# A change to a kernel

A Trainium2 kernel in Tile. Each change is traced through the code before it is run; then its result is given, and at the end why.

## The inputs

From the reference program:

~~~python
D_MODEL = 1024
BATCH = 1
SEQ = 256
DEPTH = 1
D_MIX = D_MODEL
D_ATT = D_MIX // 2
ATT_HEAD_DIM = 64
ATT_HEADS = D_ATT // ATT_HEAD_DIM
D_MLSTM = D_MIX - D_ATT
MLSTM_HEADS = 4
MLSTM_HEAD_DIM = D_MLSTM // MLSTM_HEADS
IN_WIDTH = 3 * D_ATT + 4 * D_MLSTM + 2 * MLSTM_HEADS
MOBA_BLOCK = 256
MOBA_TOPK = 3
MOBA_Q_CHUNK = 32
ROPE_THETA = 10000.0
MLSTM_CHUNK = 128
CONV_WIDTH = 4
N_GROUPS = 4
EXPERTS_PER_GROUP = 8
N_EXPERTS = N_GROUPS * EXPERTS_PER_GROUP
TOP_K_EXPERTS = 2
D_EXPERT = 512
MOE_BLOCK_ROWS = 256
NORM_EPS = 1e-6
NEG_INF = -1e30
kernel_name = "hymba_moba_mlstm_hmoe_layer"
_drawn_inputs = setup_inputs
def setup_inputs(seed: int = 0) -> dict:
    key = jax.random.key(seed)
    ks = jax.random.split(key, 24)
    def nrm(k, shape, scale):
        return jax.random.normal(k, shape, jnp.float32) * scale
    x = nrm(ks[0], (BATCH, SEQ, D_MODEL), 1.0)
    c = nrm(ks[1], (BATCH, D_MODEL), 1.0)
    positions = (jnp.arange(SEQ, dtype=jnp.int32)[None, :]
                 + jax.random.randint(ks[2], (BATCH, 1), 0, 1024, dtype=jnp.int32))
    w_ada = nrm(ks[3], (DEPTH, D_MODEL, 6 * D_MODEL), 0.5 * D_MODEL ** -0.5)
    b_ada = nrm(ks[4], (DEPTH, 6 * D_MODEL), 0.02)
    norm1_g = 1.0 + nrm(ks[5], (DEPTH, D_MODEL), 0.02)
    w_in = nrm(ks[6], (DEPTH, D_MODEL, IN_WIDTH), D_MODEL ** -0.5)
    b_gate = jnp.concatenate([
        nrm(ks[7], (DEPTH, MLSTM_HEADS), 0.1),
        jnp.linspace(3.0, 6.0, MLSTM_HEADS, dtype=jnp.float32)[None, :]
        + nrm(ks[8], (DEPTH, MLSTM_HEADS), 0.1)], axis=-1)
    conv_w = nrm(ks[9], (DEPTH, CONV_WIDTH, 2 * D_MLSTM), CONV_WIDTH ** -0.5)
    conv_b = nrm(ks[10], (DEPTH, 2 * D_MLSTM), 0.02)
    attn_out_g = 1.0 + nrm(ks[11], (DEPTH, D_ATT), 0.02)
    mlstm_out_g = 1.0 + nrm(ks[12], (DEPTH, D_MLSTM), 0.02)
    w_out = nrm(ks[13], (DEPTH, D_MIX, D_MODEL), D_MIX ** -0.5)
    norm2_g = 1.0 + nrm(ks[14], (DEPTH, D_MODEL), 0.02)
    w_rg = nrm(ks[15], (DEPTH, D_MODEL, N_GROUPS), D_MODEL ** -0.5)
    b_rg = nrm(ks[16], (DEPTH, N_GROUPS), 0.01)
    w_re = nrm(ks[17], (DEPTH, D_MODEL, N_EXPERTS), D_MODEL ** -0.5)
    b_re = nrm(ks[18], (DEPTH, N_EXPERTS), 0.01)
    w1 = nrm(ks[19], (DEPTH, N_EXPERTS, D_MODEL, D_EXPERT), D_MODEL ** -0.5)
    w3 = nrm(ks[20], (DEPTH, N_EXPERTS, D_MODEL, D_EXPERT), D_MODEL ** -0.5)
    w2 = nrm(ks[21], (DEPTH, N_EXPERTS, D_EXPERT, D_MODEL), D_EXPERT ** -0.5)
    norm_f_g = 1.0 + nrm(ks[22], (D_MODEL,), 0.02)
    return {"x": x, "c": c, "positions": positions, "w_ada": w_ada, "b_ada": b_ada,
            "norm1_g": norm1_g, "w_in": w_in, "b_gate": b_gate, "conv_w": conv_w,
            "conv_b": conv_b, "attn_out_g": attn_out_g, "mlstm_out_g": mlstm_out_g,
            "w_out": w_out, "norm2_g": norm2_g, "w_rg": w_rg, "b_rg": b_rg,
            "w_re": w_re, "b_re": b_re, "w1": w1, "w3": w3, "w2": w2, "norm_f_g": norm_f_g}
def setup_inputs(seed=0):
    import zlib
    import numpy as np
    out = dict(_drawn_inputs(seed))
    spreads = {}
    factors = {'norm1_g': 8.0,
     'conv_b': 26.945,
     'attn_out_g': 8.0,
     'mlstm_out_g': 8.0,
     'norm2_g': 5.484,
     'b_rg': 8.0,
     'b_re': 8.0,
     'norm_f_g': 8.139}
    for name, (base, spread) in spreads.items():
        noise = np.random.default_rng([zlib.crc32(name.encode()), seed]).standard_normal(out[name].shape)
        drawn = base * np.exp(spread * noise) if base else spread * noise
        out[name] = jnp.asarray(drawn.astype(out[name].dtype))
    for name, factor in factors.items():
        out[name] = (out[name] * factor).astype(out[name].dtype)
    return out
~~~

## The kernel

This version passes the check below. Parts that the changes do not touch are left out, as marked.

~~~python
import math
from contextlib import ExitStack
import concourse.bass as bass
import concourse.tile as tile
from concourse import mybir
from concourse.bass import ds
from concourse._compat import with_exitstack
F32 = mybir.dt.float32
F32R = mybir.dt.float32r
I32 = mybir.dt.int32
U32 = mybir.dt.uint32
AF = mybir.ActivationFunctionType
OP = mybir.AluOpType
AX = mybir.AxisListType
D = 1024
S = 256
# ... lines 17 to 19 left out
EPS = 1e-6
NEG = -1e30
OVQ = 4
# ... lines 23 to 34 stand in the diff
    tc: tile.TileContext,
    x: bass.AP,
# ... lines 37 to 40 left out
    wout: bass.AP,
    wexp: bass.AP,
# ... lines 43 to 49 stand in the diff
    ps = ctx.enter_context(tc.tile_pool(name="ps", bufs=1, space=bass.MemoryType.PSUM))
    def pacc(name):
        return ps.tile([128, 512], F32, name=name, tag="acc", bufs=4)
    def psm(name):
        return ps.tile([128, 512], F32, name=name, tag="sm", bufs=2)
    def pA(name):
        return ps.tile([128, 512], F32, name=name, tag="A", bufs=1)
    def pY(name):
        return ps.tile([128, 512], F32, name=name, tag="Y", bufs=1)
    def u2(name, shape=(128, 512), dt=F32):
        return wk.tile(list(shape), dt, name=name, tag="u2", bufs=6)
    def small(name, shape, dt=F32):
        return cst.tile(list(shape), dt, name=name)
    colt = small("colt", [128, 556])
    nc.sync.dma_start(colt, colp)
    xt = small("xt", [128, 2, D])
    post = small("post", [128, 2], I32)
    nc.scalar.dma_start(post, pos)
    rowt = colt[:, 480:556]
    c_col = colt[:, 0:8]
    n1g = colt[:, 8:16]
    n2g = colt[:, 16:24]
    gain = colt[:, 24:32]
    convb = colt[:, 32:40]
    convw = colt[:, 40:72].rearrange("p (i c) -> p i c", i=4)
    bada = colt[:, 72:120]
    wgate = colt[:, 120:184].rearrange("p (k n) -> p k n", k=8)
    wr = colt[:, 184:472].rearrange("p (k n) -> p k n", k=8)
# ... lines 78 to 84 stand in the diff
    order = []
    for m in range(4):
# ... lines 87 to 93 stand in the diff
    for e in range(0, NE, 4):
        order += [("e", 3 * (e + i) + j, h) for j in range(2) for h in range(2) for i in range(4)]
        order += [("e", 3 * (e + i) + 2, h) for h in range(2) for i in range(4)]
    chunks = {}
    nissued = [0]
    floating = set()
    def behind(i):
# ... lines 101 to 109 stand in the diff
    live = [0]
    keep = [KEEP]
    def issue():
        kind, j, h = order[nissued[0]][:3]
        part = order[nissued[0]][3:]
        if part == (1,):
            nissued[0] += 1
            behind(nc.sync.dma_start(chunks[kind, j, h][:, 1024:2048], srcs[kind][j, :, h * 2048 + 1024:(h + 1) * 2048]))
# ... lines 118 to 128 left out
        elif nissued[0] == len(order):
            for c, n in LAST:
                for key in order[-4:]:
                    src = srcs["e"][key[1], :, h * 2048:(h + 1) * 2048].rearrange("p (f n) -> p f n", f=4)
# ... lines 133 to 137 left out
    def free(n=1, hold=1):
        live[0] -= n
        keep[0] += hold
        fill()
# ... lines 142 to 144 left out
    def big(name, shape, dt=F32):
        live[0] += 1
        keep[0] -= 1
        assert live[0] <= SLOTS and keep[0] >= 0, (name, live, keep)
        return ringp.tile(list(shape), dt, name=name, tag="w", bufs=SLOTS)
# ... lines 150 to 155 left out
    whb = big("whb", [128, 4, 512], F32R)
    wlb = big("wlb", [128, 4, 512], F32R)
    nsplit = [0]
    parts = {}
    def split_to(n):
        while nsplit[0] < min(n, len(subs)):
            i = nsplit[0]
# ... lines 163 to 169 stand in the diff
                done()
            nsplit[0] += 1
    nused = [0]
    def take(kind, j, k):
        assert subs[nused[0]] == (kind, j, k)
        nused[0] += 1
        split_to(nused[0])
        return parts.pop((kind, j, k))
    def ahead():
        split_to(nused[0] + 3)
    cs = small("cs", [128, 8])
    A.activation(cs, c_col, AF.Silu)
    ident = small("ident", [128, 128])
    G.memset(ident, 0.0)
    G.affine_select(ident, ident, [[-1, 128]], OP.not_equal, 1.0, base=0, channel_multiplier=1)
    ones = small("ones", [128, 128])
    V.memset(ones, 1.0)
    gsel = small("gsel", [128, 8])
# ... lines 188 to 192 left out
    wg32 = misc[:, 1280:1536].rearrange("p (k n) -> p k n", k=8)
# ... lines 194 to 197 left out
    G.affine_select(us, ones, [[1, 128]], OP.is_gt, 0.0, base=0, channel_multiplier=-1)
# ... lines 199 to 203 left out
    G.iota(iot, [[1, CAP]], base=1, channel_multiplier=0, allow_small_or_imprecise_dtypes=True)
    ion32 = iot[:, 0:NE]
    ionf = small("ionf", [128, 8])
    G.iota(ionf, [[1, 8]], base=0, channel_multiplier=0, allow_small_or_imprecise_dtypes=True)
    vaug = wk.tile([128, 2, 4, 130], F32, name="vaug", tag="s4", bufs=2)
    V.memset(vaug[:, :, :, 128:130], 1.0)
    posf = small("posf", [128, 2])
    invf = rowt[:, 44:76]
    rt = u2("rt")
    ang, kq, sh_, ch_ = [rt[:, i * 64:(i + 1) * 64].rearrange("p (t f) -> p t f", t=2) for i in range(4)]
    c1 = 6.28125
# ... lines 215 to 241 stand in the diff
        q = small(name + "_q", [128, n])
        V.tensor_scalar(y.bitcast(I32), v.bitcast(I32), -0.5, 1597463007.0, op0=OP.mult, op1=OP.add)
        for _ in range(3):
            V.tensor_tensor(q, y, y, OP.mult)
            V.scalar_tensor_tensor(q, q, -0.5, v, op0=OP.mult, op1=OP.mult)
            V.scalar_tensor_tensor(y, q, 1.5, y, op0=OP.add, op1=OP.mult)
        return y
    def transpose2(src, kk, p):
        for j in range(2):
            for t in range(2):
                T.transpose(p[:, j * 256 + t * 128:j * 256 + t * 128 + 128],
                            src[:, t, (2 * kk + j) * 128:(2 * kk + j + 1) * 128], ident)
# ... lines 254 to 291 stand in the diff
    def mac1(j, k):
        if k == 0:
# ... lines 294 to 303 stand in the diff
            pend.append((j, nstep[0]))
    pend = []
    nstep = [0]
    def cols(wait=0, last=9):
        while pend and pend[0][1] + wait <= nstep[0] and pend[0][0] <= last:
            j = pend.pop(0)[0]
            ada_cols(j, rada[j])
    todo = [(j, k) for j in range(4, 10) for k in range(8)]
    def mac(n):
        nstep[0] += 1
        cols(CDEL, CLAST)
        for _ in range(n):
            if todo:
                mac1(*todo.pop(0))
    def ada_cols(j, r, pf=psm):
# ... lines 319 to 325 stand in the diff
        w = chunks["a", j, h].rearrange("p (k n) -> p k n", k=8)
# ... lines 327 to 344 stand in the diff
            for g in range(4):
                behind(T.matmul(p[32 * g:32 * g + 32, :], cs[:, 4 * kk + g:4 * kk + g + 1].to_broadcast([128, 32]),
                                wt("a", j, 4 * kk + g), start=kk == 0, stop=kk == 1))
            done()
        r = wk.tile([128, 512], F32, name=f"ada{j}", tag="aa", bufs=3)
        A.activation(r, p, AF.Copy)
        return r
    def ada_bcast(j, r, dst, pf=psm):
        p = pf("gbp")
        T.matmul(p, gsel[:, 0:1].to_broadcast([128, 128]), r, start=True, stop=False)
        for b in range(4):
            T.matmul(p[:, b * 128:(b + 1) * 128], bada[:, 4 * j + b:4 * j + b + 1].to_broadcast([128, 128]), ident,
                     start=False, stop=b == 3)
        A.activation(dst, p, AF.Copy)
    def row_bcast(c, dst, pf=psm):
        p = pf("gbp")
        for b in range(4):
            T.matmul(p[:, b * 128:(b + 1) * 128], c[:, b:b + 1].to_broadcast([128, 128]), ident,
                     start=True, stop=True)
        A.activation(dst, p, AF.Copy)
# ... lines 365 to 405 stand in the diff
        for c in range(4):
            o = p[c // 2][:, (c % 2) * 256:(c % 2 + 1) * 256]
            cc = slice(c * 128, (c + 1) * 128)
            T.matmul(o, wh[:, cc], hh[:, k], start=k == 0 and c % 2 == 0, stop=False)
            T.matmul(o, wh[:, cc], hl[:, k], start=False, stop=False)
            T.matmul(o, wl[:, cc], hh[:, k], start=False, stop=k == 7 and c % 2 == 1)
    pk = [pacc("pk0"), pacc("pk1")]
    pq = [pacc("pq0"), pacc("pq1")]
    pv = [pA("pv0"), pY("pv1")]
    for m in range(3):
        j, h = (m + 1) // 2, (m + 1) % 2
        mod_lo(2 * m)
        mod_lo(2 * m + 1)
# ... lines 419 to 454 stand in the diff
        b = u2("ropeb")
        bv = b.rearrange("p (h c f) -> p h c f", h=8, c=2)
        for c in range(2):
            V.tensor_tensor(bv[:, :, c], src[:, :, 1 - c],
                            sinb[:, t, c][:, None, :].to_broadcast([128, 8, 32]), OP.mult)
# ... lines 460 to 503 stand in the diff
        pf = pA("pf")
        T.matmul(pf[:, 0:4], uu[:, 0:128], nlf[:, 0], start=True, stop=True)
        T.matmul(pf[:, 4:8], ones, nlf[:, 0], start=True, stop=False)
        T.matmul(pf[:, 4:8], uu[:, 0:128], nlf[:, 1], start=False, stop=True)
        V.tensor_copy(nF, pf[:, 0:8].rearrange("p (t n) -> p t n", t=2))
        V.scalar_tensor_tensor(nrc, gt[:, :, 0:4], -1.0, nF, op0=OP.mult, op1=OP.subtract)
        pr = pY("pr")
        T.matmul(pr[0:4, 0:256], nlf[:, 0], uu, start=True, stop=False)
        T.matmul(pr[0:4, 128:256], nlf[:, 1], uu[:, 0:128], start=False, stop=False)
        T.matmul(pr[0:4, 0:128], gt[:, 0, 0:4], ident, start=False, stop=False)
# ... lines 514 to 521 stand in the diff
    pvt = {}
    def attn_s(h):
        p = psm("s_ps")
        b, o = h // 2, 64 * (h % 2)
        for t in range(2):
            T.matmul(p[:, t * 128:t * 128 + 128 * (t + 1)], qT[o:o + 64, b, t * 128:(t + 1) * 128],
                     kT[o:o + 64, b, 0:128 * (t + 1)], start=True, stop=True)
# ... lines 529 to 534 left out
        for t in range(2):
            A.activation(e[:, t * 128:t * 128 + 128 * (t + 1)], p[:, t * 128:t * 128 + 128 * (t + 1)], AF.Exp,
                         scale=0.125, bias=mx[:, h, t:t + 1], accum_out=rs[:, h, t:t + 1])
        att[h] = e
    def attn_t(h):
        e = att[h]
        p = pA("pt_ps")
        for b in range(3):
            T.transpose(p[:, b * 128:(b + 1) * 128], e[:, b * 128:(b + 1) * 128], ident)
        pt = u2("ptT", [128, 384])
        A.activation(pt, p[:, 0:384], AF.Copy)
        att[h] = pt
    def attn_pv(h):
        if h % 4 == 0:
            pvt[0] = pY("pv_ps")
        pt = att.pop(h)
        o = (h % 4) * 64
        p = pvt[0]
        vs = slice(h * 64, h * 64 + 64)
        T.matmul(p[:, o:o + 64], pt[:, 0:128], v_sb[:, 0, vs], start=True, stop=True)
        T.matmul(p[:, 256 + o:256 + o + 64], pt[:, 128:256], v_sb[:, 0, vs], start=True, stop=False)
        T.matmul(p[:, 256 + o:256 + o + 64], pt[:, 256:384], v_sb[:, 1, vs], start=False, stop=True)
# ... lines 557 to 570 stand in the diff
        y = rsqrt(ms.rearrange("p t h -> p (t h)"), "ar")
        V.tensor_tensor(rec, rec, y.rearrange("p (t h) -> p t h", t=2), OP.mult)
# ... lines 573 to 595 stand in the diff
        pm = pA("mb_ps")
        T.matmul(pm[:, 0:256], nsel[:, h], mr, start=True, stop=True)
        e = u2("ee", [128, 384])
        A.activation(e[:, 0:256], pm[:, 0:256], AF.Relu, bias=nrc[:, 0, h:h + 1])
        A.activation(e[:, 256:384], pm[:, 128:256], AF.Relu, bias=nrc[:, 1, h:h + 1])
        A.activation(e, e, AF.Exp, scale=-1.0)
        for b in (0, 2):
            G.affine_select(e[:, b * 128:b * 128 + 128], e[:, b * 128:b * 128 + 128], [[1, 128]], OP.is_ge, 0.0,
                            base=0, channel_multiplier=-1)
        SP[h] = e
    def ml_s(h):
        p = psm("ms_ps")
# ... lines 608 to 667 stand in the diff
        for j in range(2):
# ... lines 669 to 689 stand in the diff
    def ml_pv(h):
        sp = SP.pop(h)
        p = pY("mpv")
        T.matmul(p[:, 0:129], sp[:, 0:128], vaug[:, 0, h, 0:129], start=True, stop=True)
# ... lines 694 to 701 stand in the diff
        ahead()
        for t in range(2):
            tt = slice(t * 128, (t + 1) * 128)
# ... lines 705 to 748 stand in the diff
    def resid(n):
        ns = slice(n * 512, (n + 1) * 512)
        for t in range(2):
            y = u2("oy")
            V.tensor_tensor(y, pout[n][t], g1b[:, ns], OP.mult)
            V.tensor_tensor(xt[:, t, ns], xt[:, t, ns], y, OP.add)
            A.activation(u2("scr"), xt[:, t, ns], AF.Square, accum_out=ss2[:, t, n:n + 1])
    def x1_t(n):
        for kk in range(2 * n, 2 * n + 2):
            p = psm("x1p")
            transpose2(xt, kk, p)
            dst = x1T[:, 2 * kk:2 * kk + 2]
            src = p.rearrange("p (j n) -> p j n", j=2)
# ... lines 762 to 849 left out
    def gather(q, kk):
# ... lines 851 to 855 left out
        for k in range(4 * kk, 4 * kk + 4):
            src = p[:, (k % 4) * 128:(k % 4 + 1) * 128]
# ... lines 858 to 863 left out
    for kk in range(2):
# ... lines 865 to 875 left out
    V.tensor_scalar(w1_, ed, 1.0, None, op0=OP.add)
# ... lines 877 to 882 left out
    V.tensor_tensor(oh2, oh2, w2_[:, :, None].to_broadcast([128, 2, 8]), OP.mult)
    V.tensor_tensor(woh, oh1, oh2, OP.add)
    for t in range(2):
        V.tensor_tensor(wm[:, t].rearrange("p (g e) -> p g e", g=4), goh[:, t][:, :, None].to_broadcast([128, 4, 8]),
                        woh[:, t][:, None, :].to_broadcast([128, 4, 8]), OP.mult)
    wov = small("wov", [128, 2, NE])
    V.scalar_tensor_tensor(wov, posm, float(CAP), wm, op0=OP.is_gt, op1=OP.mult)
    cmax = small("cmax", [128, 1])
# ... lines 891 to 896 stand in the diff
    htb = u2("htb", [128, 2, 256])
    pwb = u2("pwb", [128, 2, 256])
    acc = [None] * 4
    def slotw(q):
        p = psm("pw_ps")
        for t in range(2):
            T.transpose(p[:, t * 128:(t + 1) * 128], gwb[:, q % 2, t], ident)
# ... lines 904 to 926 left out
        py = psm("f2")
# ... lines 928 to 944 left out
    def overflow():
# ... lines 946 to 955 left out
        with tc.If(n > CAP):
# ... lines 957 to 963 left out
            with tc.For_i(0, NE, 1) as ev:
# ... lines 965 to 968 left out
                for f in range(4):
                    p = pA("ov1")
                    for w_ in range(2):
                        for kh in range(2):
                            src = wexp[ds(ev * 3 + kh, 1)].rearrange("o p (k f w n) -> p (o k) f w n",
# ... lines 974 to 981 left out
                    src = wexp[ds(ev * 3 + 2, 1)].rearrange("o p (d f n) -> p (o d) f n", d=2, f=4)
# ... lines 983 to 1041 left out
    for i, (c0, n) in enumerate(cols_[1:]):
# ... lines 1043 to 1047 left out
    def finish(i):
        c0, n = cols_[i]
# ... lines 1050 to 1058 left out
    def scale(i):
        c0, n = cols_[i]
# ... lines 1061 to 1079 left out
    V.scalar_tensor_tensor(rf, tq, 1.5, rf, op0=OP.add, op1=OP.mult)
# ... lines 1081 to 1092 left out
def _layout(x, c, positions, w_ada, b_ada, norm1_g, w_in, b_gate, conv_w, conv_b, attn_out_g, mlstm_out_g,
# ... lines 1094 to 1103 left out
    wr = np.concatenate([a(w_re)[0], a(w_rg)[0]], axis=1)
    cols = [col(a(c)[0]), col(a(norm1_g)[0]), col(a(norm2_g)[0]),
            col(np.concatenate([a(attn_out_g)[0], a(mlstm_out_g)[0]])), col(a(conv_b)[0])]
# ... lines 1107 to 1133 left out
    arrays, args = {}, []
# ... lines 1135 to 1143 left out
~~~

## The check

Each version is built for the chip and then run in the instruction-level simulator with its race detector on. The run must end, and the outputs must be finite and agree with the reference within bounds. A version can fail by a data race, a semaphore race, a deadlock, NaN or inf, wrong values, a read of memory that it has not written, or a refusal by the build. The simulator fills memory that was never written with NaN and refuses most reads of bytes that still belong to an earlier tile. Tile gives a tile its slot at its first write; tiles of one tag take their slots in the order in which the code first writes them, while other ready work may be reordered; a deadlock over slots is found when the kernel is built.

## Change 1, to the kernel above

~~~diff
--- before.py
+++ after.py
@@ -23,12 +23,20 @@
 CDEL = 2
 LAST = [(0, 256), (256, 128), (384, 128)]
 CLAST = 7
-MLS = (0, 1, 2, 3)
-CT = (3, 5)
 PIN = 24
-MACS = (2, 2, 1, 0)
 SLOTS = 20
 KEEP = 8
+class InOrder:
+    def __init__(self, engine, keep):
+        self.engine, self.keep = engine, keep
+    def __getattr__(self, name):
+        f = getattr(self.engine, name)
+        def call(*args, **kw):
+            i = f(*args, **kw)
+            if hasattr(i, "ins"):
+                self.keep(i)
+            return i
+        return call
 @with_exitstack
 def tile_hybrid_layer(
     ctx: ExitStack,
@@ -43,7 +51,8 @@
     out: bass.AP,
 ):
     nc = tc.nc
-    V, A, G, T = nc.vector, nc.scalar, nc.gpsimd, nc.tensor
+    pinned = [False]
+    V, A, G, T = [InOrder(e, lambda i: P(i)) for e in (nc.vector, nc.scalar, nc.gpsimd, nc.tensor)]
     cst = ctx.enter_context(tc.tile_pool(name="cst", bufs=1))
     ringp = ctx.enter_context(tc.tile_pool(name="ring", bufs=1))
     wk = ctx.enter_context(tc.tile_pool(name="wk", bufs=1))
@@ -78,7 +87,7 @@
     nfc = colt[:, 472:480]
     srcs = {"a": wada, "i": win, "o": wout, "e": wexp}
     subs = [("i", j, 2 * m + k) for m in range(4) for j in (1, 0, 2) for k in range(2)]
-    subs += [("i", j, k) for j in (3, 4, 6, 5) for k in range(8)]
+    subs += [("i", j, k) for j in (3, 4, 5, 6) for k in range(8)]
     subs += [("o", j, 4 * h + k) for h in range(2) for j in range(2) for k in range(4)]
     def both(kind, j):
         return [(kind, j, 0), (kind, j, 1)]
@@ -87,7 +96,7 @@
         order += [("a", 2 + m // 2, m % 2)] + [("i", j, (m - 1) // 2, (m - 1) % 2) for j in (0, 2) if m > 1]
         order += [("a", m // 2, m % 2)] + [("i", j, m // 2, m % 2) for j in ((1, 0, 2), (1,), (1,), (1, 0, 2))[m]]
     ah = [("a", j, h) for j in range(4, 10) for h in range(2)]
-    ih = [("i", j, h) for j in (3, 4, 6, 5) for h in range(2)] + [("o", 0, 0), ("o", 1, 0)]
+    ih = [("i", j, h) for j in (3, 4, 5, 6) for h in range(2)] + [("o", 0, 0), ("o", 1, 0)]
     for a_, i_ in zip(ah, ih):
         order += [a_, i_]
     order += ah[len(ih):] + [("o", 0, 1), ("o", 1, 1)] + both("a", 10) + both("a", 11)
@@ -101,9 +110,9 @@
         ins = i.ins
         prev = next((x for x in reversed(nc.cur_bb.bb.instructions)
                      if x is not ins and x.engine == ins.engine and x.name not in floating), None)
-        tc.add_manual_dep(ins, prev.name, mybir.DependencyInfo(mybir.DependencyClass.NoSync,
-                                                               mybir.DependencyReason.DATA), reason="order")
-    pinned = [False]
+        if prev is not None:
+            tc.add_manual_dep(ins, prev.name, mybir.DependencyInfo(mybir.DependencyClass.NoSync,
+                                                                   mybir.DependencyReason.DATA), reason="order")
     def P(i):
         if pinned[0]:
             behind(i)
@@ -163,7 +172,7 @@
             kind, j, k = subs[i]
             hi, lo = whb[:, i % 4], wlb[:, i % 4]
             src = wt(kind, j, k)
-            P(A.activation(hi, src, AF.Copy))
+            A.activation(hi, src, AF.Copy)
             G.tensor_tensor(lo, src, hi.bitcast(F32), OP.subtract)
             parts[kind, j, k] = (hi, lo)
             if k % 4 == 3:
@@ -215,27 +224,27 @@
     c2 = 1.9350051879882812e-03
     c3 = 2 * math.pi - c1 - c2
     def rope_angles():
-        P(V.tensor_copy(posf, post))
-        for t in range(2):
-            P(V.tensor_scalar(ang[:, t], invf, posf[:, t:t + 1], None, op0=OP.mult))
-        P(V.tensor_scalar(kq, ang, 1.0 / (2 * math.pi), 12582912.0, op0=OP.mult, op1=OP.add))
-        P(V.tensor_scalar(kq, kq, -12582912.0, None, op0=OP.add))
+        V.tensor_copy(posf, post)
+        for t in range(2):
+            V.tensor_scalar(ang[:, t], invf, posf[:, t:t + 1], None, op0=OP.mult)
+        V.tensor_scalar(kq, ang, 1.0 / (2 * math.pi), 12582912.0, op0=OP.mult, op1=OP.add)
+        V.tensor_scalar(kq, kq, -12582912.0, None, op0=OP.add)
         for cc in (c1, c2, c3):
-            P(V.scalar_tensor_tensor(ang, kq, -cc, ang, op0=OP.mult, op1=OP.add))
-        P(V.tensor_scalar(ang, ang, 0.5, None, op0=OP.mult))
-        P(A.activation(sh_, ang, AF.Sin))
-        P(V.tensor_scalar(kq, ang, -1.0, None, op0=OP.mult))
-        P(V.tensor_tensor(kq, kq, ang, OP.max))
-        P(V.tensor_scalar(kq, kq, -1.0, math.pi / 2, op0=OP.mult, op1=OP.add))
-        P(A.activation(ch_, kq, AF.Sin))
+            V.scalar_tensor_tensor(ang, kq, -cc, ang, op0=OP.mult, op1=OP.add)
+        V.tensor_scalar(ang, ang, 0.5, None, op0=OP.mult)
+        A.activation(sh_, ang, AF.Sin)
+        V.tensor_scalar(kq, ang, -1.0, None, op0=OP.mult)
+        V.tensor_tensor(kq, kq, ang, OP.max)
+        V.tensor_scalar(kq, kq, -1.0, math.pi / 2, op0=OP.mult, op1=OP.add)
+        A.activation(ch_, kq, AF.Sin)
     cosb = misc[:, 640:704].rearrange("p (t f) -> p t f", t=2)
     sinb = misc[:, 1792:1920].rearrange("p (t c f) -> p t c f", t=2, c=2)
     def rope_tables():
-        P(V.tensor_tensor(cosb, sh_, sh_, OP.mult))
-        P(V.tensor_scalar(cosb, cosb, -2.0, 1.0, op0=OP.mult, op1=OP.add))
-        P(V.tensor_tensor(ch_, sh_, ch_, OP.mult))
-        P(V.tensor_scalar(sinb[:, :, 0], ch_, -2.0, None, op0=OP.mult))
-        P(V.tensor_scalar(sinb[:, :, 1], ch_, 2.0, None, op0=OP.mult))
+        V.tensor_tensor(cosb, sh_, sh_, OP.mult)
+        V.tensor_scalar(cosb, cosb, -2.0, 1.0, op0=OP.mult, op1=OP.add)
+        V.tensor_tensor(ch_, sh_, ch_, OP.mult)
+        V.tensor_scalar(sinb[:, :, 0], ch_, -2.0, None, op0=OP.mult)
+        V.tensor_scalar(sinb[:, :, 1], ch_, 2.0, None, op0=OP.mult)
     def rsqrt(v, name):
         n = v.shape[-1]
         y = small(name + "_y", [128, n])
@@ -254,38 +263,28 @@
     xT = big("xT", [128, 8, S])
     hh = big("hh", [128, 8, S], F32R)
     hl = big("hl", [128, 8, S], F32R)
+    ropd = big("ropd", [128, 2, D])
     pinned[0] = True
-    xps = [pacc(f"tp{kk}") for kk in range(4)]
-    for kk in range(4):
-        transpose2(xt, kk, xps[kk])
-    def x_evac(eng, kk):
-        dst, src = xT[:, 2 * kk:2 * kk + 2], xps[kk].rearrange("p (j n) -> p j n", j=2)
-        P(V.tensor_copy(dst, src) if eng is V else A.activation(dst, src, AF.Copy))
     ss1 = small("ss1", [128, 2])
     epsb = small("epsb", [128, 1])
     V.memset(epsb, EPS)
-    P(A.activation(ss1[:, 0:1], epsb, AF.Sqrt))
+    A.activation(ss1[:, 0:1], epsb, AF.Sqrt)
     for t in range(2):
-        P(A.activation(hl[:, 4 * t:4 * t + 4].rearrange("p k n -> p (k n)"), xt[:, t], AF.Square,
-                       accum_out=ss1[:, t:t + 1]))
+        A.activation(hl[:, 4 * t:4 * t + 4].rearrange("p k n -> p (k n)"), xt[:, t], AF.Square,
+                     accum_out=ss1[:, t:t + 1])
     v1 = small("v1", [128, 2])
     r1 = small("r1", [128, 2])
     q1 = small("q1", [128, 2])
-    rd = u2("rd", [128, 2, 128])
-    R1 = u2("R1", [128, 256])
-    behind(A.activation(q1, ss1, AF.Sqrt, scale=1.0 / D, bias=epsb))
-    def norm1_scale():
-        P(V.tensor_scalar(v1, ss1, 1.0 / D, EPS, op0=OP.mult, op1=OP.add))
-        P(V.reciprocal(r1, q1))
-        P(V.tensor_tensor(q1, r1, r1, OP.mult))
-        P(V.scalar_tensor_tensor(q1, q1, -0.5, v1, op0=OP.mult, op1=OP.mult))
-        P(V.scalar_tensor_tensor(r1, q1, 1.5, r1, op0=OP.add, op1=OP.mult))
-    def norm1_rows():
-        p = psm("rp")
-        for t in range(2):
-            P(A.activation(rd[:, t], ident, AF.Copy, scale=r1[:, t:t + 1]))
-            P(T.matmul(p[:, t * 128:(t + 1) * 128], ones, rd[:, t], start=True, stop=True))
-        P(A.activation(R1, p[:, 0:256], AF.Copy))
+    A.activation(q1, ss1, AF.Sqrt, scale=1.0 / D, bias=epsb)
+    V.tensor_scalar(v1, ss1, 1.0 / D, EPS, op0=OP.mult, op1=OP.add)
+    V.reciprocal(r1, q1)
+    V.tensor_tensor(q1, r1, r1, OP.mult)
+    V.scalar_tensor_tensor(q1, q1, -0.5, v1, op0=OP.mult, op1=OP.mult)
+    V.scalar_tensor_tensor(r1, q1, 1.5, r1, op0=OP.add, op1=OP.mult)
+    for c in range(2):
+        cc = slice(c * 512, (c + 1) * 512)
+        A.activation(ropd[:, 0, cc], xt[:, 0, cc], AF.Copy, scale=r1[:, 0:1])
+        V.tensor_scalar(ropd[:, 1, cc], xt[:, 1, cc], r1[:, 1:2], None, op0=OP.mult)
     modc = small("modc", [128, 48])
     macs = []
     rada = {}
@@ -294,10 +293,9 @@
             rada[j] = wk.tile([128, 512], F32, name=f"ada{j}", tag="aa", bufs=3)
         r, w = rada[j], wt("a", j, k)
         if k == 0:
-            i = V.tensor_scalar(r, w, cs[:, 0:1], None, op0=OP.mult)
+            V.tensor_scalar(r, w, cs[:, 0:1], None, op0=OP.mult)
         else:
-            i = V.scalar_tensor_tensor(r, w, cs[:, k:k + 1], r, op0=OP.mult, op1=OP.add)
-        behind(i)
+            V.scalar_tensor_tensor(r, w, cs[:, k:k + 1], r, op0=OP.mult, op1=OP.add)
         if k % 4 == 3:
             done()
         if k == 7:
@@ -319,7 +317,7 @@
         p = pf("modp")
         for b in range(4):
             T.matmul(p[:, b:b + 1], r[:, b * 128:(b + 1) * 128], ones[:, 0:1], start=True, stop=True)
-        i = V.tensor_tensor(modc[:, 4 * j:4 * j + 4], p[:, 0:4], bada[:, 4 * j:4 * j + 4], OP.add)
+        i = nc.vector.tensor_tensor(modc[:, 4 * j:4 * j + 4], p[:, 0:4], bada[:, 4 * j:4 * j + 4], OP.add)
         floating.add(i.ins.name)
     def ada_half(j, h):
         p = psm("adap")
@@ -327,18 +325,18 @@
         for kk in range(2):
             for g in range(4):
                 k = 4 * kk + g
-                P(T.matmul(p[32 * g:32 * g + 32, 0:256], cs[:, k:k + 1].to_broadcast([128, 32]), w[:, k],
-                           start=kk == 0, stop=kk == 1))
+                T.matmul(p[32 * g:32 * g + 32, 0:256], cs[:, k:k + 1].to_broadcast([128, 32]), w[:, k],
+                           start=kk == 0, stop=kk == 1)
         done()
         r = wk.tile([128, 256], F32, name="adah", tag="aa", bufs=3)
-        P(V.tensor_copy(r, p[:, 0:256]))
+        V.tensor_copy(r, p[:, 0:256])
         return j, h, p, r
     def ada_half_cols(half):
         j, h, p, r = half
         for b in range(2):
-            P(T.matmul(p[:, 256 + b:257 + b], r[:, b * 128:(b + 1) * 128], gsel[:, 0:1], start=True, stop=True))
+            T.matmul(p[:, 256 + b:257 + b], r[:, b * 128:(b + 1) * 128], gsel[:, 0:1], start=True, stop=True)
         c0 = 4 * j + 2 * h
-        P(V.tensor_tensor(modc[:, c0:c0 + 2], p[:, 256:258], bada[:, c0:c0 + 2], OP.add))
+        V.tensor_tensor(modc[:, c0:c0 + 2], p[:, 256:258], bada[:, c0:c0 + 2], OP.add)
     def ada_pe(j, pf):
         p = pf("adap")
         for kk in range(2):
@@ -365,41 +363,37 @@
     a1 = small("a1", [128, 8])
     def mod_a1(m):
         sl = slice(2 * m, 2 * m + 2)
-        P(V.scalar_tensor_tensor(a1[:, sl], modc[:, 8 + 2 * m:10 + 2 * m], 1.0, n1g[:, sl],
-                                 op0=OP.add, op1=OP.mult))
-    def mod_scale(m):
-        for k in range(2 * m, 2 * m + 2):
-            P(V.scalar_tensor_tensor(xT[:, k], xT[:, k], a1[:, k:k + 1], R1, op0=OP.mult, op1=OP.mult))
-    def mod_shift(m):
-        for k in range(2 * m, 2 * m + 2):
-            P(A.activation(hh[:, k], xT[:, k], AF.Identity, bias=modc[:, k:k + 1]))
-            P(A.activation(xT[:, k], xT[:, k], AF.Identity, bias=modc[:, k:k + 1]))
+        V.scalar_tensor_tensor(a1[:, sl], modc[:, 8 + 2 * m:10 + 2 * m], 1.0, n1g[:, sl],
+                                 op0=OP.add, op1=OP.mult)
+    xps = {}
+    def mod_t(m):
+        xps[m] = psm("xp")
+        transpose2(ropd, m, xps[m])
+    def mod(m):
+        for j in range(2):
+            k, src = 2 * m + j, xps[m][:, j * 256:(j + 1) * 256]
+            A.activation(hh[:, k], src, AF.Identity, scale=a1[:, k:k + 1], bias=modc[:, k:k + 1])
+            V.tensor_scalar(xT[:, k], src, a1[:, k:k + 1], modc[:, k:k + 1], op0=OP.mult, op1=OP.add)
     def mod_lo(k):
-        P(V.tensor_tensor(hl[:, k], xT[:, k], hh[:, k].bitcast(F32), OP.subtract))
+        V.tensor_tensor(hl[:, k], xT[:, k], hh[:, k].bitcast(F32), OP.subtract)
     G.memset(wg32, 0.0)
-    x_evac(V, 0)
-    x_evac(V, 1)
-    x_evac(A, 2)
-    x_evac(A, 3)
     half = ada_half(2, 0)
-    norm1_scale()
-    norm1_rows()
+    mod_t(0)
     ada_half_cols(half)
     mod_a1(0)
     half = ada_half(0, 0)
+    ada_half_cols(half)
+    mod(0)
     ahead()
-    mod_scale(0)
-    ada_half_cols(half)
-    mod_shift(0)
     def ip(p, j, k):
         wh, wl = take("i", j, k)
         ahead()
         ts = [(t, slice(t * 128, (t + 1) * 128)) for t in range(2)]
         for t, tt in ts:
-            P(T.matmul(p[t], hh[:, k, tt], wh, start=k == 0, stop=False))
-            P(T.matmul(p[t], hh[:, k, tt], wl, start=False, stop=False))
+            T.matmul(p[t], hh[:, k, tt], wh, start=k == 0, stop=False)
+            T.matmul(p[t], hh[:, k, tt], wl, start=False, stop=False)
         for t, tt in ts:
-            P(T.matmul(p[t], hl[:, k, tt], wh, start=False, stop=k == 7))
+            T.matmul(p[t], hl[:, k, tt], wh, start=False, stop=k == 7)
     def cvk(p, j, k):
         wh, wl = take("i", j, k)
         ahead()
@@ -419,36 +413,43 @@
         if m == 0:
             rope_angles()
             rope_tables()
-            P(V.tensor_copy(wg32[:, :, 0:8], wgate))
+            V.tensor_copy(wg32[:, :, 0:8], wgate)
         for n in range(6):
+            if n == 1:
+                mod_t(m + 1)
             if n == 2:
                 half = ada_half(2 + j, h)
+            if n == 3:
+                ada_half_cols(half)
+                mod_a1(m + 1)
             if n == 4:
-                ada_half_cols(half)
                 half = ada_half(j, h)
-                mod_a1(m + 1)
-                mod_scale(m + 1)
             if n == 5:
                 ada_half_cols(half)
+                mod(m + 1)
             ip((pk, pq, pv)[n // 2], (1, 0, 2)[n // 2], 2 * m + n % 2)
-        mod_shift(m + 1)
     mod_lo(6)
     mod_lo(7)
-    pinned[0] = False
     gt = small("gt", [128, 2, 8])
-    gp = psm("gp")
-    for kk in range(2):
-        for g in range(4):
-            T.matmul(gp[32 * g:32 * g + 32, 0:256], wg32[:, 4 * kk + g], xT[:, 4 * kk + g],
-                     start=kk == 0, stop=kk == 1)
     gr = u2("gr", [128, 256])
-    V.tensor_copy(gr, gp[:, 0:256])
-    ropd = big("ropd", [128, 2, D])
     k_r = ropd[:, :, 0:512]
     q_r = ropd[:, :, 512:1024]
     qkT = big("qkT", [128, 8, S])
     qT, kT = qkT[:, 0:4], qkT[:, 4:8]
     v_sb = wk.tile([128, 2, 512], F32, name="v_sb", tag="s4", bufs=2)
+    def gates_a():
+        gp = psm("gp")
+        for kk in range(2):
+            for g in range(4):
+                T.matmul(gp[32 * g:32 * g + 32, 0:256], wg32[:, 4 * kk + g], xT[:, 4 * kk + g],
+                         start=kk == 0, stop=kk == 1)
+        V.tensor_copy(gr, gp[:, 0:256])
+    def gates_b():
+        gp2 = psm("gp2")
+        for t in range(2):
+            T.matmul(gp2[:, t * 8:t * 8 + 8], gr[:, t * 128:(t + 1) * 128], gsel, start=True, stop=True)
+        V.tensor_tensor(gt, gp2[:, 0:16].rearrange("p (t n) -> p t n", t=2),
+                        rowt[:, None, 0:8].to_broadcast([128, 2, 8]), OP.add)
     def rope(p, dst, t):
         src = p.rearrange("p (h c f) -> p h c f", h=8, c=2)
         dv = dst[:, t].rearrange("p (h c f) -> p h c f", h=8, c=2)
@@ -460,44 +461,42 @@
             V.tensor_tensor(dv[:, :, c], src[:, :, c],
                             cosb[:, t][:, None, :].to_broadcast([128, 8, 32]), OP.mult)
         V.tensor_tensor(dst[:, t], dst[:, t], b, OP.add)
-    def qk_transpose(src, dst):
-        for t in range(2):
-            p = psm("qkt")
-            for b in range(4):
-                T.transpose(p[:, b * 128:(b + 1) * 128], src[:, t, b * 128:(b + 1) * 128], ident)
-            A.activation(dst[:, :, t * 128:(t + 1) * 128], p.rearrange("p (b n) -> p b n", b=4), AF.Copy)
-    for k in range(6, 8):
-        ip(pk, 1, k)
-        mac(2)
-    gp2 = psm("gp2")
-    for t in range(2):
-        T.matmul(gp2[:, t * 8:t * 8 + 8], gr[:, t * 128:(t + 1) * 128], gsel, start=True, stop=True)
-    V.tensor_tensor(gt, gp2[:, 0:16].rearrange("p (t n) -> p t n", t=2),
-                    rowt[:, None, 0:8].to_broadcast([128, 2, 8]), OP.add)
-    for t in range(2):
-        rope(pk[t], k_r, t)
+    def qk_transpose(src, dst, t):
+        p = psm("qkt")
+        for b in range(4):
+            T.transpose(p[:, b * 128:(b + 1) * 128], src[:, t, b * 128:(b + 1) * 128], ident)
+        A.activation(dst[:, :, t * 128:(t + 1) * 128], p.rearrange("p (b n) -> p b n", b=4), AF.Copy)
     nlf = small("nlf", [128, 2, 4])
     fneg = small("fneg", [128, 2, 4])
-    V.tensor_scalar(fneg, gt[:, :, 4:8], -1.0, None, op0=OP.mult)
-    V.tensor_tensor(nlf, gt[:, :, 4:8], fneg, OP.max)
-    A.activation(nlf, nlf, AF.Exp, scale=-1.0)
-    V.tensor_scalar(nlf, nlf, 1.0, None, op0=OP.add)
-    A.activation(nlf, nlf, AF.Ln)
-    V.scalar_tensor_tensor(nlf, gt[:, :, 4:8], 0.0, nlf, op0=OP.min, op1=OP.subtract)
-    V.tensor_scalar(nlf, nlf, -1.0, None, op0=OP.mult)
-    for k in range(6, 8):
-        ip(pq, 0, k)
-        mac(2)
-    qk_transpose(k_r, kT)
-    for t in range(2):
-        rope(pq[t], q_r, t)
-    for k in range(6, 8):
-        ip(pv, 2, k)
+    def forget():
+        V.tensor_scalar(fneg, gt[:, :, 4:8], -1.0, None, op0=OP.mult)
+        V.tensor_tensor(nlf, gt[:, :, 4:8], fneg, OP.max)
+        A.activation(nlf, nlf, AF.Exp, scale=-1.0)
+        V.tensor_scalar(nlf, nlf, 1.0, None, op0=OP.add)
+        A.activation(nlf, nlf, AF.Ln)
+        V.scalar_tensor_tensor(nlf, gt[:, :, 4:8], 0.0, nlf, op0=OP.min, op1=OP.subtract)
+        V.tensor_scalar(nlf, nlf, -1.0, None, op0=OP.mult)
+    ip(pk, 1, 6)
+    ip(pk, 1, 7)
+    gates_a()
+    rope(pk[0], k_r, 0)
+    ip(pq, 0, 6)
+    rope(pk[1], k_r, 1)
+    gates_b()
+    mac(1)
+    ip(pq, 0, 7)
+    forget()
+    qk_transpose(k_r, kT, 0)
+    mac(1)
+    ip(pv, 2, 6)
+    rope(pq[0], q_r, 0)
+    qk_transpose(k_r, kT, 1)
+    ip(pv, 2, 7)
+    rope(pq[1], q_r, 1)
     for t in range(2):
         A.activation(v_sb[:, t], pv[t], AF.Copy)
     free()
     cv = big("cv", [128, 8, S])
-    qk_transpose(q_r, qT)
     nF = small("nF", [128, 2, 4])
     nrc = small("nrc", [128, 2, 4])
     def gate_rows():
@@ -514,8 +513,6 @@
         T.matmul(pr[0:4, 128:256], gt[:, 1, 0:4], ident, start=False, stop=True)
         V.tensor_scalar(mrow, pr[0:4, 0:256], 0.0, None, op0=OP.max)
         V.tensor_tensor_scan(mr, mrow, mrow, 0.0, op0=OP.max, op1=OP.max)
-    free()
-    cat = big("cat", [128, 2, D])
     rs = small("rs", [128, 8, 2])
     mx = small("mx", [128, 8, 2])
     att = {}
@@ -557,14 +554,15 @@
     def attn_raw(g):
         p = pvt[0].rearrange("p (t n) -> p t n", t=2)
         A.activation(cat[:, :, g * 256:(g + 1) * 256], p, AF.Copy)
+    ms = small("ams", [128, 2, 8])
+    rec = small("arec", [128, 2, 8])
+    def attn_sq(t):
+        if t == 0:
+            V.reciprocal(rec, rs.rearrange("p h t -> p t h"))
+        sq = u2("sq")
+        A.activation(sq, cat[:, t, 0:512], AF.Square)
+        V.tensor_reduce(ms[:, t], sq.rearrange("p (h f) -> p h f", h=8), AX.X, OP.add)
     def attn_fin():
-        ms = small("ams", [128, 2, 8])
-        rec = small("arec", [128, 2, 8])
-        V.reciprocal(rec, rs.rearrange("p h t -> p t h"))
-        for t in range(2):
-            sq = u2("sq")
-            A.activation(sq, cat[:, t, 0:512], AF.Square)
-            V.tensor_reduce(ms[:, t], sq.rearrange("p (h f) -> p h f", h=8), AX.X, OP.add)
         V.tensor_tensor(ms, ms, rec, OP.mult)
         V.tensor_tensor(ms, ms, rec, OP.mult)
         V.tensor_scalar(ms, ms, 1.0 / 64, EPS, op0=OP.mult, op1=OP.add)
@@ -573,23 +571,19 @@
         for t in range(2):
             d = cat[:, t, 0:512].rearrange("p (h f) -> p h f", h=8)
             V.tensor_tensor(d, d, rec[:, t][:, :, None].to_broadcast([128, 8, 64]), OP.mult)
-    def conv(p, j):
-        for c in range(4):
-            ch = (j - 3) * 4 + c
-            u = p[c // 2][:, (c % 2) * 256:(c % 2 + 1) * 256]
-            A.activation(cv[:, ch], u, AF.Identity, scale=convw[:, 3, ch:ch + 1], bias=convb[:, ch:ch + 1])
-        for c in range(4):
-            ch = (j - 3) * 4 + c
-            u = p[c // 2][:, (c % 2) * 256:(c % 2 + 1) * 256]
-            for s_ in range(1, 4):
-                V.scalar_tensor_tensor(cv[:, ch, s_:], u[:, 0:S - s_], convw[:, 3 - s_, ch:ch + 1],
-                                       cv[:, ch, s_:], op0=OP.mult, op1=OP.add)
+    def conv(p, j, c):
+        ch = (j - 3) * 4 + c
+        u = p[c // 2][:, (c % 2) * 256:(c % 2 + 1) * 256]
+        A.activation(cv[:, ch], u, AF.Identity, scale=convw[:, 3, ch:ch + 1], bias=convb[:, ch:ch + 1])
+        for s_ in range(1, 4):
+            V.scalar_tensor_tensor(cv[:, ch, s_:], u[:, 0:S - s_], convw[:, 3 - s_, ch:ch + 1],
+                                   cv[:, ch, s_:], op0=OP.mult, op1=OP.add)
     em = small("em", [128, 2, 4])
     def em_cols():
         pmc = pY("pmc")
         for t in range(2):
             T.transpose(pmc[:, t * 4:t * 4 + 4], mr[:, t * 128:(t + 1) * 128], ident[0:4, 0:4])
-        behind(V.tensor_tensor(em, nF, pmc[:, 0:8].rearrange("p (t n) -> p t n", t=2), OP.subtract))
+        V.tensor_tensor(em, nF, pmc[:, 0:8].rearrange("p (t n) -> p t n", t=2), OP.subtract)
         A.activation(em, em, AF.Exp)
     SP = {}
     def ml_e(h):
@@ -608,60 +602,6 @@
         T.matmul(p[:, 0:256], cv[:, 4 + h, 0:128], cv[:, h, :], start=True, stop=True)
         T.matmul(p[:, 256:384], cv[:, 4 + h, 128:256], cv[:, h, 128:256], start=True, stop=True)
         V.scalar_tensor_tensor(SP[h], p[:, 0:384], 128.0 ** -0.5, SP[h], op0=OP.mult, op1=OP.mult)
-    g1b = wk.tile([128, D], F32, name="g1b", tag="g1b")
-    side = [lambda: attn_s(0), lambda: attn_s(1)]
-    def t_then_s(h):
-        attn_t(h)
-        if h + 2 < 8:
-            attn_s(h + 2)
-    def pv_then_fin(h):
-        attn_pv(h)
-        if h % 4 == 3:
-            attn_raw(h // 4)
-        if h == 7:
-            attn_fin()
-    for h in range(8):
-        side.append(lambda h=h: t_then_s(h))
-        side.append(lambda h=h: pv_then_fin(h))
-    def step():
-        if side:
-            side.pop(0)()
-    gate_rows()
-    pc = [pacc("pc0"), pacc("pc1")]
-    for k in range(8):
-        cvk(pc, 3, k)
-        step()
-        mac(MACS[0])
-    conv(pc, 3)
-    step()
-    cols()
-    row_bcast(modc[:, 16:20], g1b[:, 0:512])
-    pc = [pacc("pc0"), pacc("pc1")]
-    for k in range(8):
-        cvk(pc, 4, k)
-        step()
-        mac(MACS[1])
-    conv(pc, 4)
-    while side:
-        step()
-    free()
-    cols(last=5)
-    row_bcast(modc[:, 20:24], g1b[:, 512:1024])
-    A.activation(cv[:, 0:4], cv[:, 0:4], AF.Silu)
-    A.activation(cv[:, 4:8], cv[:, 4:8], AF.Silu)
-    po = [pacc("po0"), pacc("po1")]
-    em_cols()
-    for k in range(8):
-        ip(po, 6, k)
-        if k % 2 == 0:
-            ml_e(k // 2)
-        mac(MACS[2])
-    free()
-    for t in range(2):
-        A.activation(cat[:, t, 512:1024], po[t], AF.Tanh, scale=0.5)
-        G.tensor_scalar(cat[:, t, 512:1024], cat[:, t, 512:1024], 0.5, 0.5, op0=OP.mult, op1=OP.add)
-    ch_hi = big("cath", [128, 8, S], F32R)
-    ch_lo = big("catl", [128, 8, S], F32R)
     def cat_t(kk):
         p = psm("ct")
         transpose2(cat, kk, p)
@@ -669,21 +609,66 @@
             k = 2 * kk + j
             src = p[:, j * 256:(j + 1) * 256]
             A.activation(ch_hi[:, k], src, AF.Copy, scale=gain[:, k:k + 1])
-        for j in range(2):
-            k = 2 * kk + j
-            src = p[:, j * 256:(j + 1) * 256]
             V.scalar_tensor_tensor(ch_lo[:, k], src, gain[:, k:k + 1], ch_hi[:, k].bitcast(F32),
                                    op0=OP.mult, op1=OP.subtract)
+    g1b = wk.tile([128, D], F32, name="g1b", tag="g1b")
+    pc = [pacc("pc0"), pacc("pc1")]
+    pc4 = [pacc("pc40"), pacc("pc41")]
+    def attn(n):
+        if n < 8:
+            attn_s(n)
+        if 2 <= n < 10:
+            attn_t(n - 2)
+        if 3 <= n < 11:
+            attn_pv(n - 3)
+            if (n - 3) % 4 == 3:
+                attn_raw((n - 3) // 4)
+    for k in range(8):
+        cvk(pc, 3, k)
+        if k == 0:
+            for t in range(2):
+                qk_transpose(q_r, qT, t)
+            free()
+            cat = big("cat", [128, 2, D])
+        if k == 1:
+            gate_rows()
+        if k > 1:
+            attn(k - 2)
+        mac(1)
+    for k in range(8):
+        cvk(pc4, 4, k)
+        if k < 5:
+            attn(6 + k)
+        if k == 2:
+            free()
+        if k < 4:
+            conv(pc, 3, k)
+        if k == 4:
+            em_cols()
+        if k > 3:
+            ml_e(k - 4)
+        if k in (5, 6):
+            attn_sq(k - 5)
+        if k == 7:
+            attn_fin()
+        mac(1)
+    free()
+    ch_hi = big("cath", [128, 8, S], F32R)
+    ch_lo = big("catl", [128, 8, S], F32R)
     pvm = [pacc("pvm0"), pacc("pvm1")]
     for k in range(8):
         ip(pvm, 5, k)
-        if k in MLS:
-            ml_s(MLS.index(k))
-        if k in CT:
-            cat_t(CT.index(k))
-        mac(MACS[3])
-    free(1, 1)
-    free(2, 0)
+        if k < 4:
+            conv(pc4, 4, k)
+        if k in (1, 2):
+            cat_t(k - 1)
+        if k == 3:
+            row_bcast(modc[:, 16:20], g1b[:, 0:512])
+            A.activation(cv[:, 0:4], cv[:, 0:4], AF.Silu)
+            A.activation(cv[:, 4:8], cv[:, 4:8], AF.Silu)
+        if k > 4:
+            ml_s(k - 5)
+        mac(1)
     for t in range(2):
         A.activation(vaug[:, t, :, 0:128], pvm[t].rearrange("p (h f) -> p h f", h=4), AF.Copy)
     nsb = wk.tile([128, 4, 2, 130], F32, name="nsb", tag="s4", bufs=2)
@@ -694,8 +679,49 @@
         T.matmul(p[:, 256:385], sp[:, 128:256], vaug[:, 0, h, 0:129], start=True, stop=False)
         T.matmul(p[:, 256:385], sp[:, 256:384], vaug[:, 1, h, 0:129], start=False, stop=True)
         A.activation(nsb[:, h, :, 0:129], p.rearrange("p (t n) -> p t n", t=2)[:, :, 0:129], AF.Copy)
-    for h in range(4):
-        ml_pv(h)
+    mms = small("mms", [128, 4, 2])
+    den = small("den", [128, 4, 2])
+    dneg = small("dneg", [128, 4, 2])
+    def ml_sq(t):
+        sqm = u2("sqm")
+        sqv = sqm.rearrange("p (h f) -> p h f", h=4)
+        A.activation(sqv, nsb[:, :, t, 0:128], AF.Square)
+        V.tensor_reduce(mms[:, :, t], sqv, AX.X, OP.add)
+    def ml_den():
+        V.tensor_scalar(dneg, nsb[:, :, :, 128], -1.0, None, op0=OP.mult)
+        V.tensor_tensor(den, nsb[:, :, :, 128], dneg, OP.max)
+        V.tensor_tensor(den, den, em.rearrange("p t h -> p h t"), OP.max)
+        V.reciprocal(den, den)
+    def ml_norm():
+        V.tensor_tensor(mms, mms, den, OP.mult)
+        V.tensor_tensor(mms, mms, den, OP.mult)
+        V.tensor_scalar(mms, mms, 1.0 / 128, EPS, op0=OP.mult, op1=OP.add)
+        ym = rsqrt(mms.rearrange("p h t -> p (h t)"), "rm")
+        V.scalar_tensor_tensor(den, den, 0.5, ym.rearrange("p (h t) -> p h t", h=4), op0=OP.mult, op1=OP.mult)
+    def ml_scale(t):
+        V.tensor_tensor(nsb[:, :, t, 0:128], nsb[:, :, t, 0:128],
+                        den[:, :, t][:, :, None].to_broadcast([128, 4, 128]), OP.mult)
+    po = [pacc("po0"), pacc("po1")]
+    for k in range(8):
+        ip(po, 6, k)
+        if k == 0:
+            ml_s(3)
+        if k == 1:
+            row_bcast(modc[:, 20:24], g1b[:, 512:1024])
+        if 1 <= k < 5:
+            ml_pv(k - 1)
+        if k == 5:
+            ml_den()
+            ml_sq(0)
+        if k == 6:
+            ml_sq(1)
+            ml_norm()
+        if k == 7:
+            ml_scale(0)
+            ml_scale(1)
+        mac(1)
+    free(1, 1)
+    free(2, 0)
     pout = [[pacc("op00"), pacc("op01")], [pacc("op10"), pacc("op11")]]
     def op_k(n, k):
         wh, wl = take("o", n, k)
@@ -705,44 +731,39 @@
             T.matmul(pout[n][t], ch_hi[:, k, tt], wh, start=k == 0, stop=False)
             T.matmul(pout[n][t], ch_hi[:, k, tt], wl, start=False, stop=False)
             T.matmul(pout[n][t], ch_lo[:, k, tt], wh, start=False, stop=k == 7)
-    cols()
-    mms = small("mms", [128, 4, 2])
-    den = small("den", [128, 4, 2])
-    dneg = small("dneg", [128, 4, 2])
-    V.tensor_scalar(dneg, nsb[:, :, :, 128], -1.0, None, op0=OP.mult)
-    V.tensor_tensor(den, nsb[:, :, :, 128], dneg, OP.max)
-    V.tensor_tensor(den, den, em.rearrange("p t h -> p h t"), OP.max)
-    V.reciprocal(den, den)
-    for t in range(2):
-        sqm = u2("sqm")
-        sqv = sqm.rearrange("p (h f) -> p h f", h=4)
-        A.activation(sqv, nsb[:, :, t, 0:128], AF.Square)
-        V.tensor_reduce(mms[:, :, t], sqv, AX.X, OP.add)
-    V.tensor_tensor(mms, mms, den, OP.mult)
-    V.tensor_tensor(mms, mms, den, OP.mult)
-    V.tensor_scalar(mms, mms, 1.0 / 128, EPS, op0=OP.mult, op1=OP.add)
-    ym = rsqrt(mms.rearrange("p h t -> p (h t)"), "rm")
-    V.tensor_tensor(den, den, ym.rearrange("p (h t) -> p h t", h=4), OP.mult)
-    for h in range(4):
-        for t in range(2):
-            o = cat[:, t, 512 + h * 128:512 + (h + 1) * 128]
-            V.scalar_tensor_tensor(o, nsb[:, h, t, 0:128], den[:, h, t:t + 1], o, op0=OP.mult, op1=OP.mult)
+    def gate(t):
+        A.activation(cat[:, t, 512:1024], po[t], AF.Tanh, scale=0.5)
+        g = cat[:, t, 512:1024].rearrange("p (h f) -> p h f", h=4)
+        V.scalar_tensor_tensor(g, g, 1.0, nsb[:, :, t, 0:128], op0=OP.add, op1=OP.mult)
     a2 = small("a2", [128, 8])
-    V.scalar_tensor_tensor(a2, modc[:, 32:40], 1.0, n2g, op0=OP.add, op1=OP.mult)
     s2 = modc[:, 24:32]
     wrs = small("wrs", [128, 8, 36])
-    V.tensor_tensor(wrs, wr, a2[:, :, None].to_broadcast([128, 8, 36]), OP.mult)
-    for k in range(4):
-        op_k(0, k)
-    for k in range(4):
-        op_k(1, k)
+    def router_consts():
+        V.scalar_tensor_tensor(a2, modc[:, 32:40], 1.0, n2g, op0=OP.add, op1=OP.mult)
+        V.tensor_tensor(wrs, wr, a2[:, :, None].to_broadcast([128, 8, 36]), OP.mult)
+    op_k(0, 0)
+    for t in range(2):
+        gate(t)
+    op_k(0, 1)
+    mac(2)
+    op_k(0, 2)
+    mac(2)
+    op_k(0, 3)
+    cat_t(2)
+    mac(2)
+    op_k(1, 0)
+    cat_t(3)
+    mac(2)
+    op_k(1, 1)
+    cols()
+    op_k(1, 2)
+    op_k(1, 3)
+    router_consts()
     pcr = pA("pcr")
     for k in range(8):
         T.matmul(pcr[:, 0:36], s2[:, k:k + 1].to_broadcast([128, 128]), wr[:, k], start=k == 0, stop=k == 7)
     lgb = small("lgb", [128, 36])
     V.tensor_tensor(lgb, pcr[:, 0:36], rowt[:, 8:44], OP.add)
-    cat_t(2)
-    cat_t(3)
     free()
     x1T = big("x1T", [128, 8, S])
     ss2 = small("ss2", [128, 2, 2])
@@ -891,6 +912,7 @@
     V.tensor_reduce(cmax, pp[:, 64:96], AX.X, OP.max)
     cmaxi = small("cmaxi", [128, 1], I32)
     V.tensor_copy(cmaxi, cmax)
+    pinned[0] = False
     ysb = [wk.tile([128, D], F32, name=f"ysb{i}", tag="s4", bufs=2) for i in range(2)]
     sab = u2("sab", [128, 2, 256])
     acb = u2("acb", [128, 2, 256])
~~~

### Trace

1. The hunks in order:
   - `MLS`, `CT` and `MACS` go; class `InOrder` arrives.
   - `V, A, G, T` become wrappers that call `P`.
   - `subs` and `ih` take i-chunks 5 before 6.
   - `behind` tolerates no predecessor.
   - Explicit `P(...)` calls are dropped.
   - `ropd` moves early. x is scaled into it, transposed into sm tiles `xp`, and finished by `mod`.
   - The m loop places `mod_t`, `ada_half` and `mod` at n = 1 to 5.
   - Gates, forget, rope and transposes are interleaved with `ip`.
   - Attention, conv, `em_cols`, `ml_e`, `cat_t`, `ml_s`, `ml_pv`, norm, gate and router constants are spread over loops with `mac(1)` or `mac(2)`.
   - `pinned[0] = False` moves after `cmaxi`.

2. Is `P` defined when a wrapper calls it? The lambda looks it up at call time. The first printed wrapper call is `A.activation(cs, ...)`, after `def P`. `pinned` is set before the wrappers. This closes.

3. Do the weights come in the order of `take`? The m loop uses (1,0,2) with k = 2m, 2m+1. After it come pk 6,7, pq 6,7, pv 6,7, then 3, 4, 5, 6, then o(0,0..3) and o(1,0..3). `subs` is `(3, 4, 5, 6)` followed by o with h outermost. The assertion in `take` holds on the printed calls.

4. Can the two sm slots lock under full pinning? Before the loop, `half` holds one and `xp` the other. `ada_half_cols(half)` releases the first before the next `ada_half`. In the loop, `xp` is written at n=1 and read at n=5. The first `adap` lives n=2 to 3, the second n=4 to 5. The peak is two of two, and each release precedes the next first write in program order.

5. The acc tag, bufs=4:
   - pk and pq fill it.
   - pc0/1 are written after both `rope(pk[t])`.
   - pc40/41 are written after both `rope(pq[t])`.
   - pvm follows `conv(pc, 3, k)`.
   - po follows `conv(pc4, 4, k)`.
   - op00/01 take the slots of pvm, which is copied to `vaug` beforehand.
   - op10/11 are first written in `op_k(1, 0)`, after `gate(t)` read po.

   No slot waits on a later instruction.

6. Tags A and Y: `pf` and `pr` follow the `v_sb` copies. `pv_ps` for heads 0..3 spans `attn(3)` to `attn(6)`, and for heads 4..7 `attn(7)` to `attn(10)`. `em_cols` takes Y at k=4, after `attn(10)` has run `attn_raw(1)`. `ml_e` takes A from k=4, after `attn_t(7)` at k=3. Both are consistent.

7. Tag u2, bufs=6: in `attn(n)`, e(n), e(n-1), e(n-2), pt(n-3) and pt(n-2) give five. Later there are four `SP` tiles plus one `sq`. Whether `mr` sits in u2 is in left-out lines. The printed users fit.

8. Values in attention and mLSTM: `attn_sq` at k=5,6 follows `attn_raw(1)` at k=4, and `attn_fin` at k=7 precedes `cat_t(0)`. `ml_norm` folds den with the 0.5, and `gate` multiplies by tanh(z/2)+1, which is sigmoid(z) times two. The product agrees with the old form. `Silu` on cv runs at pvm k=3 after `conv(pc4, 4, 3)`; `ml_s(0)` is at k=5.

9. Operands of `mod`: VectorE and ScalarE each read one PSUM input with pointer scalars, and the outputs lie in SBUF. The Trainium skill's PSUM page allows these reads; both engines touch one bank, and the automatic same-bank dependencies order them. Closed.

10. Now the work queue of `mac`. `todo = [(j, k) for j in range(4, 10) for k in range(8)]` has 6 × 8 = 48 entries. Old consumption: `mac(2)` at pk 6,7 and pq 6,7 gives 8. `MACS = (2, 2, 1, 0)` over eight steps each gives 16 + 16 + 8 + 0. The total is 48, exactly the queue.

11. New consumption: two `mac(1)` around `ip(pq, 0, 7)` give 2. The loops for pc, pc4, pvm and po give 8 each, so 34. In the output section, `mac(2)` stands after `op_k(0, 1)`, `op_k(0, 2)`, `cat_t(2)` and `cat_t(3)`, giving 8. The total is 42. Is another call hidden in `ip`, `cvk`, `op_k` or `ahead`? Their bodies are printed and contain none.

12. By hand: the first mac handles (4,0). The 32nd handles (7,7). After po the 34th is (8,1). The four `mac(2)` calls run (8,2) to (8,7) and then (9,0), (9,1). Entries (9,2) to (9,7) remain. `pend.append((j, nstep[0]))` runs only for `k == 7`, so j=9 never enters `pend`.

13. `cols()` after `op_k(1, 1)` therefore emits `ada_cols(8, ...)`, which writes `modc[:, 32:36]`. The columns 36:40 come only from `ada_cols(9, ...)`. The half-block writes cover j = 0 to 3, at most columns 0:16. Nothing in the printed lines writes `modc[:, 36:40]`.

14. Then `router_consts` runs `V.scalar_tensor_tensor(a2, modc[:, 32:40], 1.0, n2g, ...)`. Four of the eight columns read were never written and hold the simulator's NaN filling. `a2` columns 4 to 7 feed `wrs` and the router logits. The read is unconditional and pinned on the Vector queue.

15. Do the earlier modulation rows arrive? `modc[:, 16:20]` needs j=4, complete at mac 8 and read at pvm k=3. `modc[:, 20:24]` needs j=5, complete at mac 16 and read in po. `s2` needs j=6,7, complete at mac 32 and emitted by `cols(CDEL, CLAST)` or `cols()`. Only j=9 is missing.

16. Side effect: `done()` at k%4 == 3 is never reached for either half of ("a", 9), so the Python count `live` likely stays two high. Whether later chunk issue then trips an assertion or a missing key depends on `fill` and the expert code, which are left out.

17. Weighing: slots, take order and operands hold in the printed code. The certain fault is the unwritten quarter of the block j=8,9 of `modc`, read while forming `a2`. It is expected to surface as a read of never-written memory. The same event could be named as NaN, and a build stop through the ring count is possible but rests on unseen lines. The forecast is a failure at that read.

Verdict before the run: it reads memory that it has not written, or goes out of bounds (chance of passing: 4 in 100).

### Result

The version read memory that it had not written, or went out of bounds.

~~~text
RuntimeError: Attempt to read data for sbuf tensor modc_157 (id: 43) accessed memory that's partially uninitialized
~~~

## Trying a fix

Steps 11 to 14 found this fault: `modc_157` is `modc`, partially uninitialized because its columns 36:40 await j=9. A repair must supply the six missing updates before `cols()`. After `op_k(1, 1)` both chunks are issued, since its `ahead()` already splits (o,0,4), later in `order`.

~~~diff
--- before.py
+++ after.py
@@ -756,4 +756,5 @@
     mac(2)
     op_k(1, 1)
+    mac(6)
     cols()
     op_k(1, 2)
~~~

The calls now total 48, so (9,7) enters `pend` and `cols()` writes `modc[:, 32:40]` before `router_consts`. Two more `done()` calls correct the ring count, and may issue later chunks sooner through the unseen `fill`. Tag aa needs slots for only j=8 and j=9. The failing version passed the build, but code after the failed read has not been shown to run, so a hidden later fault is the main risk. Chance of passing: 84 in 100.

The patched version passed the check.

The patched version passed, so 48 steps suffice for the `modc` read, and no later fault hid behind it in this check; it was not run on a chip. The patch cures the fault by supplying the missing work. It gives up spreading the last six steps between the `op_k` calls: all stand together before `cols()`. Raising the two early `mac(1)` calls and some of the eight-step loops is another place.

## Why change 1 failed

The deciding rule is the check's: a VectorE input such as this one may not cover bytes that were never written. The count comes from the code. Before the change, 8 + 16 + 16 + 8 + 0 = 48 steps emptied `todo`, so `modc[:, 32:40]` was whole before it was read to form `a2`.

A chip would be harmed (not run): by the code, four columns of `a2` would be computed from whatever SBUF held in `modc[:, 36:40]`, and they scale the router weights.

The trace in hindsight. The forecast was right. Steps 10 to 14 decided it, and the recounts 48, 42 and six missing entries hold. Step 7 left the place of `mr` to left-out lines, and step 11 did not follow `done()` below `split_to`, whose body is not printed. The patched version passes with `mac(6)`, which takes at most six entries, so at most six were left over; the printed calls leave exactly six. Step 17 calls the unwritten columns a quarter of the block j=8,9; they are half of it, four of eight columns, as step 14 says. Steps 16 and 17 left open a build stop from the ring count; the message shows that the failing version got as far as the `modc` read. The patched version runs (9,3) and (9,7), so both `done()` calls occur and that count doubt is gone.

To carry over. When a change redistributes calls that drain a fixed work list, add up the new calls against the list's length, and check that the last item's result is written before its first reader.
